# A change to a kernel

A Trainium2 kernel in raw Bass. Each change is traced through the code before it is run; then its result is given, and at the end why.

## The inputs

From the reference program:

~~~python
D_MODEL = 1024
BATCH = 1
SEQ = 256
DEPTH = 2
CHUNK = 64
N_A = DEPTH // 2
N_B = DEPTH - N_A
N_DENSE = (DEPTH + 1) // 2
N_MOE = DEPTH // 2
GMLP_CHUNK = 128
A_FFN = 6 * D_MODEL
A_HALF = A_FFN // 2
A_GROUPS = 8
A_GROUP_DIM = A_HALF // A_GROUPS
B_HEAD_DIM = 64
B_HEADS = D_MODEL // B_HEAD_DIM
Q_BLOCK = 128
D_FF = ((8 * D_MODEL // 3 + 255) // 256) * 256
N_EXPERTS = 8
TOP_K = 2
D_EXPERT = 7 * D_MODEL // 2
RMS_EPS = 1e-6
NEG_INF = -1e30
HEAD_DIM = 64
ROT_DIM = HEAD_DIM // 4
ROPE_THETA = 500000.0
DIL_GROUPS = ((128, 1), (512, 4), (2048, 16))
HEADS_PER_DIL_GROUP = 2
N_HEADS_A = len(DIL_GROUPS) * HEADS_PER_DIL_GROUP
N_HEADS_B = 6
N_HEADS_M = 4
MOBA_BLOCK = 256
MOBA_TOPK = 3
MOBA_Q_CHUNK = 32
N_MEM = 256
D_FF_2 = 4 * D_MODEL
N_BRANCH = 3
WIDTH_A = N_HEADS_A * HEAD_DIM
WIDTH_A_OUT = HEADS_PER_DIL_GROUP * HEAD_DIM
WIDTH_B = N_HEADS_B * HEAD_DIM
WIDTH_M = N_HEADS_M * HEAD_DIM
D_IN = 3 * WIDTH_A + 3 * WIDTH_B + WIDTH_M + N_BRANCH * D_MODEL
def setup_inputs(seed=0):
    out = dict(first_inputs(seed))
    for name, value in second_inputs(seed + 1).items():
        if name != "x":
            out[name + "_2"] = value
    return out
def setup_inputs(seed=0):
    import zlib
    import numpy as np
    out = dict(_drawn_inputs(seed))
    spreads = {}
    factors = {'a_v_norm_g': 3.173,
     'kv_norm_g': 8.0,
     'kv_b_f': 3.658,
     'k_norm_g': 3.925,
     'b_norm_g': 4.478,
     'q_norm_g': 8.0,
     'norm_mix_2': 3.945,
     'norm_mem_2': 8.0}
    for name, (base, spread) in spreads.items():
        noise = np.random.default_rng([zlib.crc32(name.encode()), seed]).standard_normal(out[name].shape)
        drawn = base * np.exp(spread * noise) if base else spread * noise
        out[name] = jnp.asarray(drawn.astype(out[name].dtype))
    for name, factor in factors.items():
        out[name] = (out[name] * factor).astype(out[name].dtype)
    return out
~~~

## The kernel

This version passes the check below. Parts that the changes do not touch are left out, as marked.

~~~python
import itertools
from contextlib import ExitStack
import concourse.bass as bass
from concourse import mybir
F32 = mybir.dt.float32
F32R = mybir.dt.float32r
BF16 = mybir.dt.bfloat16
I32 = mybir.dt.int32
U32 = mybir.dt.uint32
ALU = mybir.AluOpType
ACT = mybir.ActivationFunctionType
AX = mybir.AxisListType
P = 128
S = 256
NT = S // P
D = 1024
KC = D // P
BANK = 512
# ... lines 19 to 30 left out
NS = D_EXP // BANK
SLOTS = P
# ... lines 33 to 41 left out
UNIT = 2048
RING = 3
AHEAD = RING - 1
E_RAW = 7
# ... lines 46 to 101 left out
T_NUM, T_BANK, T_PREV = {}, {}, {}
def number_fills():
    last = [None, None]
    for where, keys in (("first", T_FIRST), ("layer", T_LAYER)):
        if where == "layer":
            last = [None, None]
        for n, k in enumerate(keys):
            bank = k[-1] % 2
            T_NUM[k] = n + (len(T_FIRST) if where == "layer" else 0)
            T_BANK[k] = bank
            T_PREV[k] = last[bank]
            last[bank] = k
# ... lines 114 to 125 left out
XRS = {k: n for n, k in enumerate(["O0", "Y0", "Y"])}
H_STAGE = {k: n for n, k in enumerate(["A", "F", "B", "X", "U"])}
N_STEP = N_EXP * NS
def expert_units():
    keys = []
    for g in range(N_STEP):
        keys += [("up", g, j) for j in range(4)]
        if g >= 1:
            keys += [("dn", g - 1, i) for i in range(2)]
    return keys + [("dn", N_STEP - 1, i) for i in range(2)]
EXPERT = expert_units()
N_EU = len(EXPERT)
EU = {k: n for n, k in enumerate(EXPERT)}
assert N_EU % RING == 0 and N_EU % E_RAW == 0
# ... lines 140 to 189 left out
def program(nc, x, mem, cst_d, masks_d, sml_d, gv_d, gm_d, gfin_d, a_w_spatial, kv_f, m_w_router, w_first, w_expert,
            w_layer, y_rows, out):
    ctx = ExitStack()
    with ctx:
        def sb(name, shape, dt=F32):
            return ctx.enter_context(nc.sbuf_tensor(name, shape, dt))
        def sem(name):
            return ctx.enter_context(nc.semaphore(name))
# ... lines 198 to 206 left out
        x_hi = sb("x_hi", [P, KC, S], F32R)
        x_lo = sb("x_lo", [P, KC, S], F32R)
        t_hi = sb("t_hi", [P, KC, S], F32R)
        t_lo = sb("t_lo", [P, KC, S], F32R)
# ... lines 211 to 213 left out
        qz, qzr = two_views("qz", [P, HEADS, S])
        kT, kTr = two_views("kT", [P, KC, S])
# ... lines 216 to 237 left out
        ones2 = cst[:, C_ONES:C_ONES + S]
# ... lines 239 to 261 left out
        comb = qzr[:, 4, :]
        ye_hi = qzr[:, 5:9, :].rearrange("p k n -> p (k n)")
        ye_lo = qzr[:, 9:13, :].rearrange("p k n -> p (k n)")
# ... lines 265 to 292 left out
        Y = ctx.enter_context(nc.psum_tensor("Y", [P, 4, BANK], F32))
        U = ctx.enter_context(nc.psum_tensor("U", [P, 2, BANK], F32))
        T = ctx.enter_context(nc.psum_tensor("T", [P, 2, BANK], F32))
        logit_bank = Y[:, 0:2, :].rearrange("p a n -> p (a n)")
# ... lines 297 to 299 left out
        def pair(n):
            return [U[:, t, :] for t in range(NT)] if n % 2 == 0 else [Y[:, t, :] for t in range(NT)]
        side = [Y[:, NT + t, :] for t in range(NT)]
        def branch_banks(br):
            return {0: [Y[:, 0, :], Y[:, 1, :]], 2: [U[:, 0, :], U[:, 1, :]], 1: [Y[:, 2, :], Y[:, 3, :]]}[br]
# ... lines 305 to 310 left out
        def gather_bank(m, f):
            if m == 0 and f >= 2:
                return T[:, 3 - f, :]
            return Y[:, 3 - f % 2, :]
# ... lines 315 to 426 left out
        e_loaded = [sem(f"e_loaded{i}") for i in range(E_RAW)]
        e_hi = sem("e_hi")
        e_lo = sem("e_lo")
        e_used = sem("e_used")
# ... lines 431 to 451 left out
        e_last_hi = sem("e_last_hi")
        e_last = sem("e_last")
        e_scat = sem("e_scat")
# ... lines 455 to 474 left out
        def unturned_banks(c):
            return [Y[:, 0:2, 0:S], Y[:, 2:4, 0:S]] if c == 1 else [U[:, 0:2, 0:S], T[:, 0:2, 0:S]]
# ... lines 477 to 493 left out
        def spatial_bank(j):
            return (T[:, 0, 0:A_GD], T[:, 1, 0:A_GD], Y[:, 2, 0:A_GD], Y[:, 3, 0:A_GD])[j % 4]
# ... lines 496 to 502 left out
        def turned_heads(name, g, half):
            bank = layer_bank(g) if name == "qT2" else T[:, T_BANK[name, g], :]
            return bank[half * HD:(half + 1) * HD, :].rearrange("p (k n) -> p k n", k=2)
# ... lines 506 to 542 left out
        def expert_slot(k):
            return k % RING
        def e_raw(k):
            i = k % E_RAW
            return slab(2 + i) if i < E_RAW - RING else raw[:, i - (E_RAW - RING), :]
        @block.sync
        def _(sp):
# ... lines 550 to 561 left out
            sp.sem_inc(e_lo, E_RAW)
            npass = sp.alloc_register("npass")
            with sp.Fori(0, npass) as ps:
                base = sp.snap(ps * N_EU)
                for k in range(N_EU):
                    if k == E_RAW - RING:
                        sp.wait_ge(lo_ready, N_FIRST)
                    sp.wait_ge(e_lo, base + (k + 1))
                    sp.dma_start(e_raw(k), w_expert[k]).then_inc(e_loaded[k % E_RAW], 16)
# ... lines 571 to 573 left out
            units = sp.snap(passes * N_EU + (E_RAW - RING + 1))
            for l in range(DEPTH):
                for u in range(N_FIRST, N_FIRST + N_LAYER):
                    if l == 0 and u < N_FIRST + RING:
                        sp.wait_ge(e_lo, units + (u - N_FIRST))
# ... lines 579 to 586 left out
            sp.dma_start(out[0, P:S, 0:BANK], xr[:, 1, 0:BANK]).then_inc(s_out, 16)
            sp.wait_ge(xr_ready, xr_no("O0") + DEPTH * 2 + 2)
            sp.dma_start(out[0, P:S, BANK:D], xr[:, 1, BANK:D]).then_inc(s_out, 16)
# ... lines 590 to 641 left out
        def _(act):
# ... lines 643 to 746 left out
            def split_o1(dest, g, l=None):
                act.wait_ge(o1_scaled, half_no(g, l))
                act.activation(dest[:, chunks_of(g, l), P:S], turned_rows(1, g, l), ACT.Copy).then_inc(o1_hi, 1)
# ... lines 750 to 778 left out
            for kc in range(KC):
# ... lines 780 to 783 left out
                act.activation(x_hi[:, kc, :], T[:, kc % 2, q // 2 * S:(q // 2 + 1) * S], ACT.Copy,
# ... lines 785 to 875 left out
            act.sem_inc(e_used, RING)
# ... lines 877 to 880 left out
            def output(e):
# ... lines 882 to 885 left out
                for n in range(2):
                    last = act.activation(y_sb[:, n * BANK:(n + 1) * BANK], Y[:, n, :], ACT.Copy)
# ... lines 888 to 892 left out
            with act.Fori(0, npass) as ps:
# ... lines 894 to 897 left out
                base = act.snap(ps * N_EU)
                ld = act.snap(ps * (N_EU // E_RAW * 16))
                step0 = act.snap(ps * N_STEP)
                k = 0
                def e_hi_next():
                    nonlocal k
                    s = expert_slot(k)
                    act.wait_ge(e_loaded[k % E_RAW], ld + (k // E_RAW + 1) * 16)
                    act.wait_ge(e_used, base + (k + 1))
# ... lines 907 to 919 left out
                for g in range(N_STEP):
                    e, s = g // NS, g % NS
                    if s == 1 and e >= 1:
                        e_ahead(EU["up", g, 0])
                        act.wait_ge(e_used, base + (EU["dn", g - 2, 1] + 1 + RING))
                        output(e)
                    if g == 0:
                        e_ahead(EU["up", 0, 1])
                        second_expert((3,))
                        e_ahead(EU["up", 0, 2])
                        act.wait_ge(e_used, base + RING)
                        output(0)
                        act.wait_ge(e_used, base + (EU["up", 0, 1] + 1 + RING))
                        act.activation(gu[:, 0, :], U[:, 0, :], ACT.Silu).then_inc(e_silu, 1)
                    if g == 1:
                        e_ahead(EU["up", 1, 1])
                        second_expert((2,))
                    e_ahead(EU["up", g, 3])
                    if g >= 1:
                        act.wait_ge(e_used, base + (EU["up", g, 3] + 1 + RING))
                        act.wait_ge(e_hid, step0 + g)
                        act.activation(gu[:, 0, :], U[:, 0, :], ACT.Silu).then_inc(e_silu, 1)
                        e_ahead(EU["dn", g - 1, 1] - (1 if g == N_STEP - 1 else 0))
# ... lines 943 to 956 left out
            act.wait_ge(e_used, passes * N_EU + 1)
# ... lines 958 to 960 left out
            act.activation(ye_hi[:, 0:BANK], Y[:, 0, :], ACT.Copy).then_inc(e_last_hi, 1)
            act.wait_ge(e_used, passes * N_EU + RING)
            act.activation(ye_hi[:, BANK:D], Y[:, 1, :], ACT.Copy).then_inc(e_last_hi, 1)
# ... lines 964 to 1024 left out
        def _(dve):
# ... lines 1026 to 1080 left out
            def split_o0(hi_d, lo_d, l=None):
                dve.wait_ge(o0_turned, 1 if l is None else l + 2)
                for g in range(2):
                    c = half_of(g, l)
                    dve.tensor_tensor(xr[:, 0, c], xr[:, 0, c], Y[:, g, 0:c.stop - c.start], ALU.mult).then_inc(o0_scaled, 1)
# ... lines 1086 to 1101 left out
            def split_o1(hi_d, lo_d, g, l=None):
                dve.wait_ge(o1_hi, half_no(g, l))
                k = chunks_of(g, l)
                dve.tensor_tensor(lo_d[:, k, P:S], turned_rows(1, g, l), hi_d[:, k, P:S].bitcast(F32),
# ... lines 1106 to 1133 left out
            def mlp_unturned(l):
# ... lines 1135 to 1139 left out
                for c in range(1, NU):
                    if c == 1:
                        ahead(("mu", 1, 0), l)
                        dve.wait_ge(m_row, l + 1)
                        dve.tensor_copy(rs_row, T[:, 1, 0:S]).then_inc(m_rsb, 1)
# ... lines 1145 to 1148 left out
                    for p in range(2):
# ... lines 1150 to 1155 left out
                        dve.scalar_tensor_tensor(gu[:, p, :].rearrange("p (b n) -> p b n", b=2), unturned_banks(c)[p], 0.0,
                                                 rs_row.unsqueeze(1).to_broadcast([P, 2, S]),
# ... lines 1158 to 1186 left out
            def add_tile(t):
                for n in range(2):
                    hs = h[:, t, n * BANK:(n + 1) * BANK]
                    last = dve.tensor_tensor(hs, hs, Y[:, 2 * t + n, :], ALU.add)
# ... lines 1191 to 1193 left out
            def softmax(items, beside, ready, finish, l=None):
                for i in range(-1, len(items)):
# ... lines 1196 to 1200 left out
                    if i + 1 < len(items):
# ... lines 1202 to 1205 left out
                        for bank in range(2 if n > 1 else 1):
                            j = slice(bank * per, min((bank + 1) * per, n)) if n > 1 else slice(0, 1)
# ... lines 1208 to 1227 left out
            for kc in range(KC):
                u, q = kc // 4, kc % 4
                dve.wait_ge(na_hi, kc + 1)
                dve.scalar_tensor_tensor(x_lo[:, kc, :], T[:, kc % 2, q // 2 * S:(q // 2 + 1) * S],
# ... lines 1232 to 1321 left out
            order(dve.tensor_copy(fe[0:HEADS, :], T[0:HEADS, 0, S:2 * S]))
            dve.tensor_tensor(fz[0:HEADS, :], T[0:HEADS, 0, 0:S], fe[0:HEADS, :], ALU.mult).then_inc(t_done, 1)
# ... lines 1324 to 1410 left out
            dve.memset(comb.bitcast(F32), 0.0).then_inc(e_comb, 1)
# ... lines 1412 to 1468 left out
            def add_gated(e, j, bank):
                hs = h[:, j // 2, j % 2 * BANK:(j % 2 + 1) * BANK]
                return dve.scalar_tensor_tensor(hs, bank, gates[:, j // 2, e:e + 1], hs, ALU.mult, ALU.add)
# ... lines 1472 to 1506 left out
            with dve.Fori(0, npass) as ps:
                back0 = dve.snap(ps * (16 * 2 * NT))
                y_step0 = dve.snap(ps * Y_STEPS)
                base = dve.snap(ps * N_EU)
# ... lines 1511 to 1513 left out
                def e_lo_next():
                    nonlocal k
                    s = expert_slot(k)
                    dve.wait_ge(e_hi, base + (k + 1))
                    dve.tensor_tensor(w_lo[:, s, :], e_raw(k), w_hi[:, s, :].bitcast(F32), ALU.subtract).then_inc(e_lo, 1)
# ... lines 1519 to 1530 left out
                for g in range(N_STEP):
                    e, s = g // NS, g % NS
                    if s == 1 and e >= 1:
                        e_ahead(EU["up", g, 0])
                    if s == 0 and e % 2 == 1 and e + 1 < N_EXP:
                        dispatch((e + 1) // 2)
                    if g == 0:
                        e_ahead(EU["up", 0, 2])
                        second_expert((3,))
                    if g == 1:
                        e_ahead(EU["up", 1, 1])
                        second_expert((2,))
                    e_ahead(EU["up", g, 3] - (1 if g < 2 else 0))
                    dve.wait_ge(e_silu, step0 + (g + 1))
                    if g == 0:
                        dve.wait_ge(e_used, base + (EU["up", 0, 3] + 1 + RING))
                    dve.tensor_tensor(pr[:, 0, :], gu[:, 0, :], U[:, 1, :], ALU.mult).then_inc(e_hid, 1)
                    if g >= 1:
                        e_ahead(EU["dn", g - 1, 1] - (1 if g == N_STEP - 1 else 0))
                    else:
                        e_ahead(EU["up", 0, 3])
# ... lines 1552 to 1564 left out
                    if (e, s) == (N_EXP - 1, turn_step):
                        dve.wait_ge(e_turn, ps + 1)
                        dve.tensor_copy(comb, Y[:, 2, 0:S]).then_inc(e_comb, 1)
# ... lines 1568 to 1579 left out
            for b in range(2):
                c = slice(b * BANK, (b + 1) * BANK)
                dve.wait_ge(e_last_hi, b + 1)
                dve.tensor_tensor(ye_lo[:, c], Y[:, b, :], ye_hi[:, c].bitcast(F32), ALU.subtract).then_inc(e_last, 1)
            for l in range(DEPTH):
# ... lines 1585 to 1591 left out
                def add_last(t):
                    if l > 0:
                        return add_tile(t)
                    dve.wait_ge(e_scat, t + 1)
                    add_gated(N_EXP - 1, 2 * t, Y[:, 2 * t, :])
                    dve.wait_ge(e_scat, t + 3)
                    return add_gated(N_EXP - 1, 2 * t + 1, Y[:, 2 * t + 1, :])
# ... lines 1599 to 1719 left out
            for n in range(2):
# ... lines 1721 to 1725 left out
                dve.tensor_tensor(h[:, 1, c], h[:, 1, c], Y[:, NT + n, :], ALU.add).then_inc(h_done, 1)
# ... lines 1727 to 1738 left out
        def _(pe):
# ... lines 1740 to 1796 left out
            def down_tile(key, t, a_hi, a_lo, first, final, between=None):
                s = unit_slot(UNITS[key])
                tok = slice(t * P, (t + 1) * P)
                for q in range(2):
                    if q == 1 and between is not None:
                        between()
                    for n in range(2):
                        w = slice(q * D + n * BANK, q * D + (n + 1) * BANK)
                        last = products(Y[:, 2 * t + n, :], a_hi[:, q, tok], a_lo[:, q, tok], w_hi[:, s, w], w_lo[:, s, w],
# ... lines 1806 to 1812 left out
            def down_by_columns(key, t, a_hi, a_lo):
                s = unit_slot(UNITS[key])
                tok = slice(t * P, (t + 1) * P)
                for n in range(2):
                    for q in range(2):
                        w = slice(q * D + n * BANK, q * D + (n + 1) * BANK)
                        last = products(Y[:, 2 * t + n, :], a_hi[:, q, tok], a_lo[:, q, tok], w_hi[:, s, w], w_lo[:, s, w],
# ... lines 1820 to 1823 left out
            def down_last_two(keys, parts, between, l=None, split=None):
                for t in range(NT):
                    for m, key in enumerate(keys):
# ... lines 1827 to 1836 left out
                        elif m == 1:
# ... lines 1838 to 1840 left out
            def out_moved(key, second, of_tile1, between, l=None):
                part = lambda i: (x_hi[:, 2 * i:2 * i + 2, :], x_lo[:, 2 * i:2 * i + 2, :])
                for t, i in ((0, 0), (0, 1), (1, 0), (1, 1)):
# ... lines 1844 to 1848 left out
                    elif (t, i) == (0, 1):
# ... lines 1850 to 1853 left out
                    elif t == 0:
# ... lines 1855 to 1867 left out
            def turn_rows(name, rows, l=None, groups=4, start=0):
                for g in range(start, groups):
                    bank = fill((name, g), l)
                    t, k0, tok = token_tile(g)
                    for i in range(4):
                        c = (k0 + i) * P
                        last = pe.transpose(bank[:, i * P:(i + 1) * P], rows[:, t, c:c + P], ident)
                    last.then_inc(t_filled, 3 if (name, g) == ("nKV", 3) else 1)
            def turn_hidden(key, chunks, l=None):
                pe.wait_ge(hid_ready, hid(key, l))
                for b in range(chunks // 2):
                    k = (*key, b) if chunks == 4 else key
                    bank = fill(k, l)
                    for i in range(2):
                        for t in range(NT):
                            c = (2 * b + i) * P
                            last = pe.transpose(bank[:, i * S + t * P:i * S + (t + 1) * P], pr[:, t, c:c + P], ident)
# ... lines 1885 to 1889 left out
            def up_unturned(c, l):
                for hf in range(2):
                    if (c, hf) == (1, 1):
                        pe.wait_ge(m_diag, l + 1)
                        pe.matmul(T[:, 1, 0:S], ones, rs_diag, start=True, stop=True).then_inc(m_row, 1)
                    s = unit_slot(UNITS["mu", c, hf])
                    pe.wait_ge(lo_ready, used(("mu", c, hf), l))
                    for b in range(4):
# ... lines 1898 to 1904 left out
                        bank = unturned_banks(c)[b // 2][:, b % 2, :]
                        for q in range(4):
                            kc = 4 * hf + q
                            w = slice(q * BANK + b * P, q * BANK + (b + 1) * P)
                            pe.matmul(bank, w_hi[:, s, w], x_hi[:, kc, :], start=kc == 0, stop=False)
                            pe.matmul(bank, w_hi[:, s, w], x_lo[:, kc, :], start=False, stop=False)
                            last = pe.matmul(bank, w_lo[:, s, w], x_hi[:, kc, :], start=False, stop=kc == KC - 1)
# ... lines 1912 to 1973 left out
            def spatial():
                for j in range(NT * A_GROUPS):
# ... lines 1976 to 1979 left out
                    elif j >= 4:
# ... lines 1981 to 1983 left out
            def turn_o0(chunks, l=None):
                pe.wait_ge(*((xr_ready, xr_no("O0")) if l is None else (o0_ready, l + 1)))
                for c in range(chunks):
                    last = turn_scale(Y[:, c // 4, c % 4 * P:(c % 4 + 1) * P], 0, c, l)
                last.then_inc(o0_turned, 1)
            def turn_scale(bank, t, c, l):
                rows = gate_t[:, t, :] if l is None else xr[:, 1, :]
                return pe.transpose(bank, rows[:, c * P:(c + 1) * P], ident)
# ... lines 1992 to 1996 left out
            def softmax(items, value, beside, l=None):
                def logits(i):
# ... lines 1999 to 2017 left out
                    for n, head, kp, kt, v, mask, forget in tiles:
# ... lines 2019 to 2025 left out
                        elif halves:
# ... lines 2027 to 2069 left out
            def keep_warm(n, bank=U[:, 0, :]):
                for i in range(n):
                    pe.matmul(bank, t_lo[:, 6, 0:P], t_lo[:, 4:6, :].rearrange("p k n -> p (k n)"), start=True, stop=True)
            def turn_x(groups):
                for g in groups:
                    bank = fill(("nA", g))
                    for i in range(2):
                        for t in range(NT):
# ... lines 2078 to 2082 left out
                            last = pe.transpose(bank[:, i * S + t * P:i * S + (t + 1) * P], h[:, t, c:c + P], ident)
# ... lines 2084 to 2089 left out
            for c in range(NA):
# ... lines 2091 to 2105 left out
                if c == 2:
                    pe.wait_ge(s_wsp, 16)
                    for i in range(2):
                        bank = fill(("wsT", i))
                        for q in range(4):
                            last = pe.transpose(bank[:, q * P:(q + 1) * P], ws[:, 4 * i + q, :], ident)
# ... lines 2112 to 2115 left out
            def forget_rows():
                pe.wait_ge(f_wf, 1)
                bank = fill(("fT", 0))
                for kc in range(KC):
                    w_f = [wf2[:, kc, n * HEADS:(n + 1) * HEADS] for n in range(2)]
                    for n, (w, part) in enumerate(((w_f[0], x_hi), (w_f[0], x_lo), (w_f[1], x_hi))):
                        last = pe.matmul(bank[0:HEADS, 0:S], w, part[:, kc, :],
# ... lines 2123 to 2125 left out
                for t in range(NT):
                    last = pe.matmul(bank[0:HEADS, S + t * P:S + (t + 1) * P], ones[:, 0:HEADS], diag[:, t, :], start=True, stop=True)
                last.then_inc(t_filled, 1)
            def turn_heads(name, rows, groups):
                for g in groups:
                    before = odd_no(name, g) - 2
                    if before > 0:
                        pe.wait_ge(odd_done, before)
                    bank = fill((name, g))
                    for i in range(2):
                        for t in range(NT):
                            c = (2 * g + i) * P
                            last = pe.transpose(bank[:, i * S + t * P:i * S + (t + 1) * P], rows[:, t, c:c + P], ident)
                    last.then_inc(t_filled, 1)
            for n in range(4):
                if n == 0:
                    up_moved(QKVG[0], pair(0), "nKV", h, h_tile("F"))
                else:
                    if n == 2:
                        pe.wait_ge(t_done, filled(("nB", 1)))
                        forget_rows()
                    if n >= 2:
                        pe.wait_ge(proj_out, proj(QKVG[n]) - 2)
                    for hf in range(2):
                        up_unit(QKVG[n], hf, pair(n), *((x_hi, x_lo) if QKVG[n][0] == "kv" else (t_hi, t_lo)))
                        if n == 1 and hf == 0:
                            turn_rows("nB", h, groups=2)
                        if n == 3 and hf == 0:
                            pe.wait_ge(v_ready, NT + 1)
                            turn_heads("kT", k_t, range(2))
            turn_heads("kT", k_t, range(2, 4))
            for hf in range(2):
                beside_unit(("kv", 2), hf, True, x_hi, x_lo)
            pe.wait_ge(proj_out, proj(("bi", 1)))
            up_unit(("kv", 3), 0, pair(0), x_hi, x_lo)
            pe.wait_ge(v_ready, NT + 2)
            turn_heads("qT", q_t, range(2))
            pe.wait_ge(lo_ready, used(("kv", 3, 1)))
            up_tile(("kv", 3), 1, 0, pair(0), x_hi, x_lo)
            turn_heads("qT", q_t, range(2, 4))
            up_tile(("kv", 3), 1, 1, pair(0), x_hi, x_lo).then_inc(unit_used, 1)
            pe.wait_ge(t_done, filled(("qT", 3)))
            pe.wait_ge(odd_done, odd_no("qT", 3))
            pe.wait_ge(s_ncum, 32)
            pe.wait_ge(s_zero, 1)
            pe.wait_ge(s_bf, 2)
            def beside1(i):
                for n in BESIDE1[i + 1]:
                    u, t = n // NT, n % NT
                    beside_half(("bi", 2 + u // 2), u % 2, t, t_hi, t_lo, signal=bi_tile0 if n == 6 else None)
            softmax(ITEMS1, lambda tile: v_t[:, tile[2], tile[3][1] * HD:(tile[3][1] + 1) * HD], beside1)
            pe.wait_ge(o0_done, half_no(1))
            out_moved("bo", lambda: turn_o1(1), lambda g: pe.wait_ge(o1_done, g + 1), lambda: turn_first("nM", h, h_tile("B")))
            pe.wait_ge(r_wr, 1)
            for t in range(NT):
                if t == 1:
                    h_tile("B")(1)
                    turn_rows("nM", h, start=2)
                    keep_warm(7, Y[:, 2, :])
                pe.wait_ge(t_done, filled(("nM", 2 * t + 1)))
                for n, part in enumerate((x_hi, x_lo)):
                    for kc in range(KC):
                        last = pe.matmul(U[:, t, 0:2 * N_EXP], part[:, kc, t * P:(t + 1) * P], wr2[:, kc, :],
                                         start=n == 0 and kc == 0, stop=n == 1 and kc == KC - 1)
            last.then_inc(r_logits, 1)
            keep_warm(9, Y[:, 2, :])
            pe.wait_ge(r_chosen, 1)
            pe.matmul(U[:, 0, 16:16 + N_EXP], tri, chosen[:, 0, :], start=True, stop=True)
            pe.matmul(U[:, 1, 16:16 + N_EXP], ones, chosen[:, 0, :], start=True, stop=False)
            pe.matmul(U[:, 1, 16:16 + N_EXP], tri, chosen[:, 1, :], start=False, stop=True)
            pe.matmul(U[:, 0, 32:32 + N_EXP], ones, chosen[:, 0, :], start=True, stop=False)
            pe.matmul(U[:, 0, 32:32 + N_EXP], ones, chosen[:, 1, :], start=False, stop=True).then_inc(r_place, 1)
            keep_warm(6, Y[:, 2, :])
            pe.wait_ge(xr_rounded, NT)
            pe.wait_ge(xr_split, 1)
            def gather(m, f):
                for i in range(2):
                    bank = gather_bank(m, f)[:, i * 2 * SLOTS:(i + 1) * 2 * SLOTS]
                    c = slice((2 * f + i) * P, (2 * f + i + 1) * P)
                    for t in range(NT):
                        pe.matmul(bank, xr_hi[:, t, c], disp[m % 2][:, t, :], start=t == 0, stop=False)
                        if (m, f, i, t) == (0, 0, 0, 1):
                            keep_warm(2, U[:, 1, :])
# ... lines 2209 to 2219 stand in the diff
                n0 = pe.snap(ps * N_EXP)
                base = pe.snap(ps * N_EU)
                step0 = pe.snap(ps * N_STEP)
                gath0 = pe.snap(ps * (4 * N_EXP))
                pe.wait_ge(e_disp, disp0 + 1)
                pe.wait_ge(e_comb, ps + 1)
                for f in range(4):
                    gather(0, f)
                def e_up(g):
                    if g >= 1:
                        pe.wait_ge(e_hid, step0 + g)
                    if g % NS == 0 and g > 0:
                        pe.wait_ge(e_glo, gath0 + expert_tokens_no(g // NS))
                    g_hi, g_lo = gathered(g // NS)
                    for j in range(4):
                        k = EU["up", g, j]
                        r = expert_slot(k)
                        pe.wait_ge(e_lo, base + (k + 1 + E_RAW))
                        for q in range(4):
                            if g == 0 and j < 2 and q in (0, 2):
                                pe.wait_ge(e_glo, gath0 + (2 * j + q // 2 + 1))
                            kc = 4 * (j % 2) + q
                            w = slice(q * BANK, (q + 1) * BANK)
                            last = products(U[:, j // 2, :], g_hi[:, kc, :], g_lo[:, kc, :], w_hi[:, r, w], w_lo[:, r, w],
                                            kc == 0, kc == KC - 1)
                        last.then_inc(e_used, 1)
                def e_down(g, units):
                    e, s = g // NS, g % NS
                    if s == 0 and 0 in units:
                        pe.wait_ge(e_yhi, n0 + (e + 1))
                    pe.wait_ge(e_tlo, step0 + (g + 1))
                    for i in units:
                        k = EU["dn", g, i]
                        r = expert_slot(k)
                        pe.wait_ge(e_lo, base + (k + 1 + E_RAW))
                        for q in range(2):
                            c = 4 * (g % 2) + 2 * i + q
                            for n in range(2):
                                w = slice(q * D + n * BANK, q * D + (n + 1) * BANK)
                                last = products(Y[:, n, :], t_hi[:, c, 0:SLOTS], t_lo[:, c, 0:SLOTS], w_hi[:, r, w], w_lo[:, r, w],
                                                s == 0 and i == 0 and q == 0, s == NS - 1 and i == 1 and q == 1)
                        last.then_inc(e_used, 1)
# ... lines 2262 to 2280 stand in the diff
                    if g >= 1:
                        e_down(g - 1, (0,))
                    if (e, s) == (N_EXP - 1, turn_step):
                        for t in range(NT):
                            c = slice(e % 2 * SLOTS, (e % 2 + 1) * SLOTS)
                            last = pe.transpose(Y[:, 2, t * P:(t + 1) * P], disp[e // 2 % 2][:, t, c].bitcast(F32), ident)
                        last.then_inc(e_turn, 1)
                    for f in FILLS[s] if e % 2 == 1 and e + 1 < N_EXP else ():
                        m = (e + 1) // 2
                        if f == 0:
                            pe.wait_ge(e_disp, disp0 + (m + 1))
                        elif f >= 2:
                            pe.wait_ge(e_glo, gath0 + gathered_no(m, f - 2, 1))
                        gather(m, f)
                    if g < 2:
                        pe.wait_ge(e_glo, gath0 + gathered_no(0, 3 - g, 1))
                    pe.wait_ge(e_hid, step0 + (g + 1))
                    for q in range(4):
                        last = pe.transpose(T[:, g % 2, q * P:(q + 1) * P], pr[:, 0, q * P:(q + 1) * P], ident)
                    last.then_inc(e_tf, 1)
                    if g >= 1:
                        e_down(g - 1, (1,))
                e_down_last()
                pe.wait_ge(r_done, 1)
                pe.reg_load(npass, npass_i[0:1, 0:1])
            passes = pe.value_load(npass_i[0:1, 0:1], min_val=1, max_val=2)
# ... lines 2307 to 2315 stand in the diff
                    turn_first("nX", h, h_tile("X", l), l)
                    keep_warm(6)
                for c in range(NQ):
                    if c == 0:
                        up_moved(("in", 0), pair(0), "nX", h, h_tile("X", l), l)
                    else:
                        project(("in", c), c, x_hi, x_lo, l)
                    if c in (1, 2):
                        pe.wait_ge(s_mem, l * 16 + 16)
                        turn_rows("nMem", memr, l, groups=2 * c, start=2 * c - 2)
                pe.wait_ge(t_done, filled(("nMem", 3), l))
                project(("mk", 0), NQ, t_hi, t_lo, l)
                def gates(b):
                    key, hf = gate_unit(b)
                    beside_unit(key, hf, b == 0, x_hi, x_lo, l)
                def gates_half(n):
                    key, hf = gate_unit(n // NT)
                    beside_half(key, hf, n % NT, x_hi, x_lo, l)
                def beside2(i):
                    for n in BESIDE2[i + 1]:
                        gates_half(n)
                gates(0)
                pe.wait_ge(v_ready, l + (NT + 3))
                pe.wait_ge(proj_out, proj(("mk", 0), l))
                a0, b0, m0 = 0, 3 * W_A, 3 * W_A + 3 * W_B
                q_at = [(qkv, a0 + i * P) for i in range(3)] + [(qkv, b0 + i * P) for i in range(3)] + [(qkv, m0 + i * P) for i in range(2)]
                k_at = [(qkv, a0 + W_A + i * P) for i in range(3)] + [(qkv, b0 + W_B + i * P) for i in range(3)] + [(km, i * P) for i in range(2)]
                for name, cols in (("qT2", q_at), ("kT2", k_at)):
                    for g in range(4):
                        if name == "kT2":
                            pe.wait_ge(t_done, filled(("qT2", g), l))
                            pe.wait_ge(odd_done, odd_no("qT2", g, l))
                        elif g < 2:
                            fill((name, g), l)
                        bank = layer_bank(g)
                        for i in range(2):
                            rows, c = cols[2 * g + i]
                            for t in range(NT):
                                last = pe.transpose(bank[:, i * S + t * P:i * S + (t + 1) * P], rows[:, t, c:c + P], ident)
                        last.then_inc(t_filled, 1)
                    gates(1 if name == "qT2" else 2)
                pe.wait_ge(t_done, filled(("kT2", 3), l))
                def value(tile, both=False):
                    which, head = tile[3]
                    if both:
                        c = a0 + 2 * W_A + head // 2 * P
                        return qkv[:, tile[2], c:c + P]
                    rows, c = {"a": (qkv, a0 + 2 * W_A), "b": (qkv, b0 + 2 * W_B), "m": (km, W_M)}[which]
                    return rows[:, tile[2], c + head * HD:c + (head + 1) * HD]
                softmax(ITEMS2, value, beside2, l)
                gates_half(2 * (2 * NG) - 2)
                gates_half(2 * (2 * NG) - 1)
                y_rows = lambda t, l=l: pe.wait_ge(xr_ready, xr_no(("Y0", "Y")[t], l))
                def branch_part(kc, t):
                    u, q = ("pj", kc // 2), kc % 2
                    br = BRANCH[kc]
                    s = unit_slot(UNITS[u])
                    tok = slice(t * P, (t + 1) * P)
                    first, last_part = BRANCH.index(br) == kc, kc + 1 == KB or BRANCH[kc + 1] != br
                    if t == 0 and q == 0:
                        pe.wait_ge(lo_ready, used(u, l))
                    if t == 1 and first:
                        pe.wait_ge(branch, pj_no(br, 0, l))
                    for n in range(2):
                        w = slice(q * D + n * BANK, q * D + (n + 1) * BANK)
                        last = products(branch_banks(br)[n], t_hi[:, kc, tok], t_lo[:, kc, tok], w_hi[:, s, w], w_lo[:, s, w],
                                        first, last_part)
                    if t == 1 and q == 1:
                        last.then_inc(unit_used, 1)
                    elif last_part:
                        last.then_inc(pj_sums, 1)
                pe.wait_ge(o0_done, half_no(1, l))
                for kc in range(KB):
                    if kc == 1:
                        pe.wait_ge(o1_scale, half_no(1, l))
                    if kc == 3:
                        pe.wait_ge(proj_out, proj(("in", NQ + GATES[-1]), l))
                    branch_part(kc, 0)
                pe.wait_ge(o1_done, half_no(1, l))
                for kc in range(KB):
# ... lines 2396 to 2407 left out
def constants(np):
# ... lines 2409 to 2414 left out
    c[:, C_ONES:C_ONES + S] = 1.0
# ... lines 2416 to 2419 left out
    angle = np.arange(S, dtype=np.float32)[:, None] * inv_freq[None, :]
# ... lines 2421 to 2424 left out
def laid_out(np, a):
# ... lines 2426 to 2439 left out
    for e in range(N_EXP):
        up = cols(a["m_w_in"][0, e]).reshape(2, NS, 2, P, UNIT)
        dn = rows(a["m_w_out"][0, e]).reshape(NS, 2, P, UNIT)
        for k, (kind, g, i) in enumerate(EXPERT):
            if g // NS == e:
                expert[k] = up[i // 2, g % NS, i % 2] if kind == "up" else dn[g % NS, i]
# ... lines 2446 to 2453 left out
def kernel(**inputs):
# ... lines 2455 to 2481 left out
    out = nc.dram_tensor("out", (1, S, D), F32, kind="ExternalOutput").ap()
# ... lines 2483 to 2485 left out
~~~

## The check

Each version is built for the chip and then run in the instruction-level simulator with its race detector on. The run must end, and the outputs must be finite and agree with the reference within bounds. A version can fail by a data race, a semaphore race, a deadlock, NaN or inf, wrong values, a read of memory that it has not written, or a refusal by the build. The simulator fills memory that was never written with NaN and refuses most reads of bytes that still belong to an earlier tile.

## Change 1, to the kernel above

~~~diff
--- before.py
+++ after.py
@@ -2209,11 +2209,14 @@
                             pe.wait_ge(xr_split, NT)
                         last = pe.matmul(bank, xr_lo[:, t, c], disp[m % 2][:, t, :], start=False, stop=t == NT - 1)
                 last.then_inc(e_gath, 1)
-            def put_back(j, bank):
-                t, n = j // 2, j % 2
+            def put_back(n):
                 c = slice(n * BANK, (n + 1) * BANK)
-                pe.matmul(bank, comb[:, t * P:(t + 1) * P], ye_hi[:, c], start=True, stop=False)
-                pe.matmul(bank, comb[:, t * P:(t + 1) * P], ye_lo[:, c], start=False, stop=True).then_inc(e_scat, 1)
+                pe.wait_ge(e_last_hi, n + 1)
+                pe.matmul(Y[:, 2 + n, :], comb[:, P:S], ye_hi[:, c], start=True, stop=False)
+                pe.wait_ge(e_last, n + 1)
+                pe.matmul(Y[:, n, :], comb[:, 0:P], ye_hi[:, c], start=True, stop=False)
+                pe.matmul(Y[:, n, :], comb[:, 0:P], ye_lo[:, c], start=False, stop=True).then_inc(e_scat, 1)
+                pe.matmul(Y[:, 2 + n, :], comb[:, P:S], ye_lo[:, c], start=False, stop=True).then_inc(e_scat, 1)
             npass = pe.alloc_register("npass")
             with pe.Fori(0, npass) as ps:
                 disp0 = pe.snap(ps * (N_EXP // 2))
@@ -2262,19 +2265,21 @@
                 def e_down_last():
                     g = N_STEP - 1
                     pe.wait_ge(e_tlo, step0 + N_STEP)
-                    for i in range(2):
-                        k = EU["dn", g, i]
-                        r = expert_slot(k)
-                        pe.wait_ge(e_lo, base + (k + 1 + E_RAW))
-                        for n in range(2):
+                    for n in range(2):
+                        for i in range(2):
+                            k = EU["dn", g, i]
+                            r = expert_slot(k)
+                            if n == 0:
+                                pe.wait_ge(e_lo, base + (k + 1 + E_RAW))
                             for q in range(2):
                                 c = 4 * (g % 2) + 2 * i + q
                                 w = slice(q * D + n * BANK, q * D + (n + 1) * BANK)
                                 last = products(Y[:, n, :], t_hi[:, c, 0:SLOTS], t_lo[:, c, 0:SLOTS], w_hi[:, r, w], w_lo[:, r, w],
                                                 False, i == 1 and q == 1)
-                            if (i, n) == (1, 0):
+                            if n == 1:
+                                last.then_inc(e_used, 1)
+                            elif i == 1:
                                 last.then_inc(e_half, 1)
-                        last.then_inc(e_used, 1)
                 for g in range(N_STEP):
                     e, s = g // NS, g % NS
                     e_up(g)
@@ -2307,9 +2312,7 @@
             pe.wait_ge(e_comb, passes + 1)
             pe.wait_ge(e_glo, passes * (4 * N_EXP))
             for n in range(2):
-                pe.wait_ge(e_last, n + 1)
-                for t in range(NT):
-                    put_back(2 * t + n, Y[:, 2 * t + n, :])
+                put_back(n)
                 keep_warm(1 + n)
             for l in range(DEPTH):
                 if l == 0:
~~~

### Trace

1. The diff in order, without judgement.
 - Hunk 1: `put_back(j, bank)` becomes `put_back(n)`. It now holds two accumulation groups, Y[:, 2+n] and Y[:, n], reading `comb`, `ye_hi` and `ye_lo`. It waits on `e_last_hi` and `e_last` and increments `e_scat` twice.
 - Hunk 2: the loops of `e_down_last` are exchanged, n outside and i inside. The `e_lo` wait runs only for n == 0. `e_used` increments move to n == 1, and `e_half` to (n, i) = (0, 1).
 - Hunk 3: the caller loses its `e_last` wait and its t loop and calls `put_back(n)`, then `keep_warm(1 + n)`.

2. `e_scat` order. Previously the sequence was j = 0, 2 for n = 0 and j = 1, 3 for n = 1, so the counts 1, 2, 3, 4 meant Y0, Y2, Y1, Y3. Now, for n = 0, the stop matmul of Y0 increments first and that of Y2 second; for n = 1, Y1 then Y3. DVE reads with `dve.wait_ge(e_scat, t + 1)` for Y[2t] and `t + 3` for Y[2t+1]: count 1 gives Y0, 3 gives Y1, 2 gives Y2, 4 gives Y3. The Trainium skill's TensorE page says matmuls start and complete in program order, so every count names its bank with both products landed.

3. Operands of the first new matmul: `pe.matmul(Y[:, 2 + n, :], comb[:, P:S], ye_hi[:, c], start=True, stop=False)`. `comb` is `qzr[:, 4, :]`, S = 256 wide, so `comb[:, P:S]` is 128 columns, the former t = 1 slice. `ye_hi` is four rows of 256, i.e. 1024 columns; c is 0:512 or 512:1024. The output is one 512-column fp32 bank. All of this is legal, with the same dtypes as before.

4. Is `ye_hi[:, c]` written by then? ACT writes columns 0:512 with the first `.then_inc(e_last_hi, 1)` and 512:1024 with the second. PE waits `e_last_hi` for n + 1 = 1, then 2. The matching half has landed. Only ACT's two activations are printed as incrementing it, in order on one engine, so no other increment can meet that wait.

5. Is Y[:, 2+n] free after only `e_last_hi`, when it used to wait for `e_last`? Its earlier users in the expert loop are the gathers (`gather_bank` returns Y[:, 3 - f % 2] except m = 0, f ≥ 2) and the comb transpose into Y[:, 2, 0:S]. The comb reader is `dve.tensor_copy(comb, Y[:, 2, 0:S]).then_inc(e_comb, 1)`, and PE still waits `e_comb >= passes + 1`: one memset plus one copy per pass. For the gathers PE still waits `e_glo >= passes * (4 * N_EXP)`, 32 per pass, the full count of split chunks. The consumer lines of the gathers are left out, but both waits stand in front of `put_back`. The same `e_comb` count covers the read of `comb`.

6. Does PE's early write to Y2 collide with the readers of Y0 and Y1? At n = 0, ACT may be reading Y1 and DVE Y0 for `ye_lo`. Those are banks 0 and 1, while PE writes bank 2. At n = 1, PE writes bank 3 while DVE reads bank 1, and possibly banks 0 and 2 in `add_last`. DVE's read of bank 2 needs `e_scat` 2, issued after the last write there. The skill's PSUM page places collisions per bank and quadrant, so these are apart.

7. Is Y[:, n] overwritten before its reads end? `pe.wait_ge(e_last, n + 1)` precedes `pe.matmul(Y[:, n, :], ..., start=True`. `e_last` comes from DVE's `ye_lo` subtraction, which itself waited for ACT's read through `e_last_hi`. Both readers of the bank are finished, and `ye_lo[:, c]` exists before either lo product.

8. Two accumulation groups are open at once. Y[2+n] opens, Y[n] opens and closes, then Y[2+n] closes. A `start` clears bits over its own 2 KiB bank only; the banks are distinct, so the later lo product adds. `keep_warm` goes to U[:, 0], outside both, after each pair has stopped. Each bank still gets hi then lo.

9. `e_down_last`, with N_EU = 6·N_STEP units. The last four are dn(N−2, 0), dn(N−2, 1), dn(N−1, 0), dn(N−1, 1), numbered N_EU−4 to N_EU−1. Could waiting for both units before any `e_used` increment block? PE needs `e_lo >= base + N_EU + 7` for unit N_EU−1, with 7 preloaded. Its hi split waits `e_used >= base + N_EU`. With RING = 3 preloaded, that is N_EU−3 units used, through N_EU−4. `e_down(g - 1, (0,))` released that unit earlier. No wait there needs the delayed increment.

10. Are the weights ready for n = 1, which has no `e_lo` wait? Both waits ran on the same queue at n = 0. Can a slot be refilled before n = 1 reads it? Slots of units N_EU−2 and N_EU−1 are released only by `last.then_inc(e_used, 1)` at (1, 0) and (1, 1). At (1, 0), both uses of unit N_EU−2, (0, 0) and (1, 0), are behind it in issue order, and matmuls complete in that order. The totals remain two per pass.

11. Readers of Y0. `e_half` rises after (n, i) = (0, 1), the last write of Y0; everything later goes to Y1. The wait that consumes `e_half` would sit in lines 958 to 960, which are left out. `act.wait_ge(e_used, passes * N_EU + 1)` needs N_EU−2 units of the last pass, all before `e_down_last`, so it does not mix with the moved increments. Y1 is read after `passes * N_EU + RING`, met only by the final increment at (1, 1), which follows every Y1 write.

12. Second pass: `output(0)` waits `e_used >= base + RING`, all units of the pass before, so both banks are complete. Next-pass unit 0 goes into the slot of dn(N−2, 1), already released; unit 1 waits for the (1, 0) increment, which PE makes without needing it. The register-based bases are unchanged.

13. Sums and flags. Every product in `e_down_last` keeps `start` False, as the expert's s = 0 step opened both banks. `stop` is set at i = 1, q = 1 for each n. Per bank the order of the four terms is i0q0, i0q1, i1q0, i1q1, identical to before. `last` exists wherever it is incremented, and (0, 0) makes no increment.

14. Weighing: no step leaves a fault. The riskiest new access is the write of Y[:, 2+n] before `e_last`; `pe.wait_ge(e_comb, passes + 1)` and the `e_glo` wait cover its bank, and the `e_last_hi` wait covers its operand. A remaining doubt is the unseen `e_half` wait, whose meaning "Y0 complete" is preserved. The forecast is that the version passes.

Verdict before the run: it passes the check (chance of passing: 92 in 100).

### Result

The version passed the check.

## Why change 1 passed

A near version failed with a data race:

~~~text
PsumBankConflict: PSUM bank conflict (core 0): PE WRITE(Y) and the earlier DVE READ(Y) both use PSUM bank 0, partitions 0-31, and nothing orders them: the earlier instruction is DVE instruction #931 and engine PE is only synchronized with DVE instructions through #929.
Prior Instruction I-8604 : DVE TensorTensor wait:S[e_last_hi]>=1 out=[dt.float32r@qz_r_set+2304:[[4096, 128], [1, 512]]] in=[dt.float32@Y_set:[[2048, 128], [1, 512]], dt.float32@qz_r_set+1280:[[4096, 128], [1, 512]]] op=AluOpType.subtract  update:S[e_last]++1
[cut]
~~~

From that version to this one:

~~~diff
--- before.py
+++ after.py
@@ -2213,10 +2213,9 @@
                 c = slice(n * BANK, (n + 1) * BANK)
                 pe.wait_ge(e_last_hi, n + 1)
-                for t in range(NT):
-                    pe.matmul(Y[:, 2 * t + n, :], comb[:, t * P:(t + 1) * P], ye_hi[:, c], start=True, stop=False)
+                pe.matmul(Y[:, 2 + n, :], comb[:, P:S], ye_hi[:, c], start=True, stop=False)
                 pe.wait_ge(e_last, n + 1)
-                for t in range(NT):
-                    pe.matmul(Y[:, 2 * t + n, :], comb[:, t * P:(t + 1) * P], ye_lo[:, c], start=False, stop=True)\
-                        .then_inc(e_scat, 1)
+                pe.matmul(Y[:, n, :], comb[:, 0:P], ye_hi[:, c], start=True, stop=False)
+                pe.matmul(Y[:, n, :], comb[:, 0:P], ye_lo[:, c], start=False, stop=True).then_inc(e_scat, 1)
+                pe.matmul(Y[:, 2 + n, :], comb[:, P:S], ye_lo[:, c], start=False, stop=True).then_inc(e_scat, 1)
             npass = pe.alloc_register("npass")
             with pe.Fori(0, npass) as ps:
~~~

The easiest place to break is the early start of the restored sums. Banks Y[:, 0, :] and Y[:, 1, :] still hold the last expert's output while DVE forms `ye_lo[:, c]` from `Y[:, b, :]` minus `ye_hi[:, c]`. `e_last_hi` says only that ACT has written `ye_hi`; that DVE read is finished when `e_last` rises.

Here `pe.wait_ge(e_last, n + 1)` precedes every write to `Y[:, n, :]`. Only `Y[:, 2 + n, :]` is written earlier. DVE's subtraction does not read that bank, and its copy of `comb` out of Y[:, 2, 0:S] is covered by `pe.wait_ge(e_comb, passes + 1)`.

The near version ran both t before `e_last`, so t = 0, n = 0 wrote bank 0. The message names that pair: a PE write to Y against DVE's subtract reading Y bank 0, which waits `e_last_hi` >= 1 and raises `e_last`. Its operands at offsets 2304 and 1280 are rows 9 and 5 of `qzr`, the starts of `ye_lo` and `ye_hi`. PE was synchronized with DVE only through #929, and the read is #931.

The deciding rule, in the message and in the Trainium skill's PSUM page, is that accesses by two engines to one bank and quadrant must be ordered; reuse of live data requires it too.

The trace in hindsight. The forecast was right. Step 7 decided it: `pe.wait_ge(e_last, n + 1)` stands before the first write of `Y[:, n, :]`. Step 5 closed the companion risk, the early write of `Y[:, 2 + n, :]`, with the `e_comb` and `e_glo` waits. Recounted: `e_scat` 1 to 4 name Y0, Y2, Y1, Y3; unit N_EU-1 needs `e_lo` at base + N_EU + 7; and `passes * N_EU + 1` is reached with N_EU-2 units of the last pass used. Step 11 rested on the left-out wait for `e_half`, and step 5 on left-out readers of the gathers; the pass settles both doubts for the simulator. No run on a chip is given.

To carry over. When a PSUM write moves ahead of a wait, check for each bank separately who still reads it: a semaphore that says the high part was copied out does not say that the engine computing the remainder from the same bank has finished.
